# A change to a kernel

A Trainium2 kernel in Tile. Each change is traced through the code before it is run; then its result is given, and at the end why.

## The inputs

From the reference program:

~~~python
D_MODEL = 2048
BATCH = 1
SEQ = 256
DEPTH = 1
GRID_W = 64
CTX_LEN = 256
EPS = 1e-6
MLA_HEADS = 8
MLA_NOPE = 128
MLA_ROPE = 64
MLA_V = 128
MLA_Q_RANK = 512
MLA_KV_RANK = 512
MLA_SCALE = (MLA_NOPE + MLA_ROPE) ** -0.5
ROPE_BASE = 10000.0
NA_HEADS = 4
NA_HEAD_DIM = 128
NA_KH = 8
NA_KW = 16
NA_SCALE = NA_HEAD_DIM ** -0.5
FN_GROUPS = 4
FN_CH = 128
MLA_WIDTH = MLA_HEADS * MLA_V
NA_WIDTH = NA_HEADS * NA_HEAD_DIM
FN_WIDTH = FN_GROUPS * FN_CH
MIX_WIDTH = MLA_WIDTH + NA_WIDTH + FN_WIDTH
IN_SPLITS = (MLA_Q_RANK, MLA_KV_RANK, MLA_ROPE, NA_WIDTH, NA_WIDTH, NA_WIDTH, FN_WIDTH)
IN_COLS = sum(IN_SPLITS)
D_FF = 5632
CONV_W = 3
Q_BLOCK = 128
kernel_name = 'hybrid_mla_natten_fnet_convffn_prefix'
_drawn_inputs = setup_inputs
def setup_inputs(seed: int = 0) -> dict:
    key = jax.random.key(seed)
    ks = jax.random.split(key, 24)
    D = D_MODEL
    def nrm(k, shape, scale):
        return jax.random.normal(k, shape, jnp.float32) * scale
    return {
        'x': nrm(ks[0], (BATCH, SEQ, D), 1.0),
        'c': nrm(ks[1], (BATCH, D), 1.0),
        'ctx': nrm(ks[2], (BATCH, CTX_LEN, D), 1.0),
        'c_ctx': nrm(ks[3], (D,), 1.0),
        'w_mod': nrm(ks[4], (DEPTH, D, 6 * D), D ** -0.5),
        'b_mod': nrm(ks[5], (DEPTH, 6 * D), 0.02),
        'g_attn': 1.0 + nrm(ks[6], (DEPTH, D), 0.02),
        'g_ffn': 1.0 + nrm(ks[7], (DEPTH, D), 0.02),
        'w_in': nrm(ks[8], (DEPTH, D, IN_COLS), D ** -0.5),
        'g_q': 1.0 + nrm(ks[9], (DEPTH, MLA_Q_RANK), 0.02),
        'w_uq': nrm(ks[10], (DEPTH, MLA_Q_RANK, MLA_HEADS * (MLA_NOPE + MLA_ROPE)), MLA_Q_RANK ** -0.5),
        'g_kv': 1.0 + nrm(ks[11], (DEPTH, MLA_KV_RANK), 0.02),
        'w_ukv': nrm(ks[12], (DEPTH, MLA_KV_RANK, MLA_HEADS * (MLA_NOPE + MLA_V)), MLA_KV_RANK ** -0.5),
        'na_rpb': nrm(ks[13], (DEPTH, NA_HEADS, 2 * NA_KH - 1, 2 * NA_KW - 1), 0.1),
        'w_fnet': nrm(ks[14], (DEPTH, FN_GROUPS, FN_CH, FN_CH), FN_CH ** -0.5),
        'w_out': nrm(ks[15], (DEPTH, MIX_WIDTH, D), MIX_WIDTH ** -0.5),
        'w_up': nrm(ks[16], (DEPTH, D, 2 * D_FF), D ** -0.5),
        'conv_w': nrm(ks[17], (DEPTH, CONV_W, 2 * D_FF), CONV_W ** -0.5),
        'conv_b': nrm(ks[18], (DEPTH, 2 * D_FF), 0.02),
        'w_down': nrm(ks[19], (DEPTH, D_FF, D), D_FF ** -0.5),
        'g_final': 1.0 + nrm(ks[20], (D,), 0.02),
    }
def setup_inputs(seed=0):
    import zlib
    import numpy as np
    out = dict(_drawn_inputs(seed))
    spreads = {}
    factors = {'g_attn': 8.0,
     'g_ffn': 3.832,
     'g_q': 8.0,
     'g_kv': 8.0,
     'na_rpb': 8.0,
     'conv_b': 4.87,
     'g_final': 2.891}
    for name, (base, spread) in spreads.items():
        noise = np.random.default_rng([zlib.crc32(name.encode()), seed]).standard_normal(out[name].shape)
        drawn = base * np.exp(spread * noise) if base else spread * noise
        out[name] = __import__('jax').numpy.asarray(drawn.astype(out[name].dtype))
    for name, factor in factors.items():
        out[name] = (out[name] * factor).astype(out[name].dtype)
    return out
~~~

## The kernel

This version passes the check below. Parts that the changes do not touch are left out, as marked.

~~~python
from contextlib import ExitStack
import concourse.bass as bass
import concourse.tile as tile
from concourse import mybir
from concourse._compat import with_exitstack
F32 = mybir.dt.float32
F32R = mybir.dt.float32r
AF = mybir.ActivationFunctionType
ALU = mybir.AluOpType
AX = mybir.AxisListType
PSUM = bass.MemoryType.PSUM
P = 128
D = 2048
KT = 16
SEQ = 256
CTX = 256
EPS = 1e-6
MLA_SCALE = 192 ** -0.5
# ... lines 19 to 24 stand in the diff
for _n, _w in (("ident", 128), ("sel", 2), ("c2", 32), ("c1", 16), ("bm1", 64), ("ga", 32), ("gq", 4),
               ("gkv", 4), ("gffn", 16), ("bsh2", 16), ("bsc2", 16), ("conv", 352)):
    SM[_n] = (_o, _o + _w)
    _o += _w
SM_W = _o
@with_exitstack
def block_kernel(ctx: ExitStack, tc: tile.TileContext, a, out):
    nc = tc.nc
    act, dve, pe, pool, sync = nc.scalar, nc.vector, nc.tensor, nc.gpsimd, nc.sync
    const = ctx.enter_context(tc.tile_pool(name="const", bufs=1))
    sp = ctx.enter_context(tc.tile_pool(name="sp", bufs=1))
    pp = ctx.enter_context(tc.tile_pool(name="pp", bufs=1, space=PSUM))
    cnt = [0]
    def nm(s):
# ... lines 39 to 47 stand in the diff
        return sp.tile([P, w], F32, tag="ty", bufs=24, name=nm(s), padded_shape=None) if False else sp.tile(
            [P, w], F32, tag=f"ty{8 if w <= 8 else 32}", bufs=16 if w <= 8 else 3, name=nm(s))
    def bank(s="ps"):
        return pp.tile([P, 512], F32, tag="ps", bufs=8, name=nm(s))
    sm = const.tile([P, SM_W], F32, name="sm")
    act.dma_start(sm, a["small"])
    def smv(n):
        lo, hi = SM[n]
        return sm[:, lo:hi]
    ident = smv("ident")
    rope = const.tile([P, 2, SEQ], F32, name="rope")
    act.dma_start(rope, a["rope"])
    ones_r = const.tile([P, P], F32R, name="ones_r")
    dve.memset(ones_r.bitcast(F32), 1.0)
    ones = const.tile([P, P], F32, name="ones")
    dve.memset(ones, 1.0)
    mhalf = const.tile([P, 8], F32, name="mhalf")
    dve.memset(mhalf, -0.5)
    cs = const.tile([P, KT, 32], F32, name="cs")
    dve.memset(cs, 0.0)
    act.activation(cs[:, :, 0:2], smv("c2").rearrange("p (k j) -> p k j", j=2), AF.Silu)
    c1 = const.tile([P, KT], F32, name="c1")
    act.activation(c1, smv("c1"), AF.Silu)
    def rstd(dst, ssq, n):
        w = ssq.shape[-1]
        v = tiny(w, "v")
        dve.tensor_scalar(v, ssq, 1.0 / n, EPS, ALU.mult, ALU.add)
        pool.tensor_tensor(dst, v, mhalf[:, :w], ALU.pow)
    def mm3(ps, lH, lL, rH, rL, first, last, skip=False):
        pe.matmul(ps, lH, rH, start=first, stop=False, skip_group_check=skip)
        pe.matmul(ps, lH, rL, start=False, stop=False, skip_group_check=skip)
        pe.matmul(ps, lL, rH, start=False, stop=last, skip_group_check=skip)
    def split(H, L, src, scale=None):
        if scale is None:
            act.copy(H, src)
            dve.tensor_tensor(L, src, H.bitcast(F32), ALU.subtract)
        else:
            act.activation(H, src, AF.Identity, bias=0.0, scale=scale)
            dve.scalar_tensor_tensor(L, src, scale, H.bitcast(F32), ALU.mult, ALU.subtract)
    order = []
# ... lines 88 to 95 stand in the diff
        order += [("u", 2 * j + s) for j in range(lo, lo + n) for s in range(2)]
        order += [("d", (lo // 4 + q) * 4 + nb) for nb in range(4) for q in range(n // 4)]
    src = {"m": ("wm1", 2048), "A": ("wA", 1536), "V": ("wV", 2048), "B": ("wB", 2048), "F": ("wF", 2048),
# ... lines 99 to 169 stand in the diff
                    dve.tensor_tensor(gt[:, col : col + 512], ps, gt[:, col : col + 512], ALU.add)
                else:
                    for j in range(4):
                        kt = col // 128 + j
                        junk = b1((P, P), s="junk")
                        o = 0 if kind == "sh" else 1
                        dve.scalar_tensor_tensor(junk, ps[:, j * 128 : (j + 1) * 128], 1.0, ident, ALU.mult, ALU.mult,
                                                 accum_out=b2v[:, o, kt : kt + 1])
                yield
    m2 = mod2()
    m2_done = [0]
    def fill(n):
        for _ in range(n):
            try:
                next(m2)
                m2_done[0] += 1
            except StopIteration:
                return
    def fill_to(n):
        fill(max(0, n - m2_done[0]))
    xT = [b8([P, 4, 512], s="xT") for _ in range(4)]
    ssx = const.tile([P, 4], F32, name="ssx")
    rx = const.tile([P, 4], F32, name="rx")
    xt = []
    for t in range(4):
        x_ = b8([P, D], s="x")
        act.dma_start(x_, (a["x"] if t < 2 else a["ctx"])[(t % 2) * P : (t % 2 + 1) * P, :])
        xt.append(x_)
    for t in range(4):
        junk = b8([P, D], s="junk")
        act.activation(junk, xt[t], AF.Square, accum_out=ssx[:, t : t + 1])
        rstd(rx[:, t : t + 1], ssx[:, t : t + 1], D)
        dve.tensor_scalar(xt[t], xt[t], rx[:, t : t + 1], None, ALU.mult)
    for kt in range(KT):
        ps = bank()
        for t in range(4):
# ... lines 206 to 218 stand in the diff
                          tile_position=(0, 32 * k))
        sb = b2(s="part")
        act.copy(sb, part)
        return sb
    def mod1_sel(g, sb):
        ps = bank("sel")
        for s in range(4):
            pe.matmul(ps[:, 2 * s : 2 * s + 2], sb[:, s * P : (s + 1) * P], smv("sel"), start=True, stop=True)
        t = tiny(8, "mt")
        tv = t.rearrange("p (s j) -> p s j", j=2)
        dve.tensor_tensor(tv, ps[:, 0:8].rearrange("p (s j) -> p s j", j=2), bm1[:, g], ALU.add)
        dve.scalar_tensor_tensor(tv[:, 2:4], tv[:, 2:4], 1.0, ga[:, g], ALU.add, ALU.mult)
        for s in range(2):
            kt = 2 * g + s
            m = kt // 4
            if hx[m] is None:
                hx[m] = b8([P, 2, 4, SEQ], F32R, s="hx")
                hc[m] = b8([P, 2, 4, SEQ], F32R, s="hc")
            for j, hh in enumerate((hx, hc)):
                xs = xT[m][:, kt % 4, j * SEQ : (j + 1) * SEQ]
                A, B = tv[:, 2 + s, j : j + 1], tv[:, s, j : j + 1]
                H, L = hh[m][:, 0, kt % 4, :], hh[m][:, 1, kt % 4, :]
                h32 = b1(s="h32")
                dve.tensor_scalar(h32, xs, A, B, ALU.mult, ALU.add)
                act.activation(H, xs, AF.Identity, bias=B, scale=A)
                dve.tensor_tensor(L, h32, H.bitcast(F32), ALU.subtract)
    def hsl(hh, kt, lo=0, n=SEQ):
# ... lines 246 to 256 stand in the diff
        sb = mod1_mm(g)
        if g:
            g1(g - 1)
        mod1_sel(g, sb)
    g1(7)
    knH, knL = b8([P, 4, 512], F32R, s="knH"), b8([P, 4, 512], F32R, s="knL")
    ckv = b8([P, 4, 512], s="ckv")
    ssk = const.tile([P, 512], F32, name="ssk")
    def ckv_evac(i, ps):
        act.copy(ckv[:, i, :], ps)
        if i == 0:
            act.activation(ssk, ps, AF.Square)
# ... lines 269 to 283 stand in the diff
                mm3(ps[:, SEQ:], lH, lL, *hsl(hc, kt), first=False, last=(kt == KT - 1), skip=True)
# ... lines 285 to 298 stand in the diff
        split(vnH[:, i, :], vnL[:, i, :], ps)
    for i in range(2):
# ... lines 301 to 307 stand in the diff
        sw, r = b1(s="sw"), b1(s="rr")
        dve.stream_shuffle(sw, ps, SWAP16)
        dve.tensor_tensor(r, ps, rope[:, 0, :], ALU.mult)
        dve.tensor_tensor(sw, sw, rope[:, 1, :], ALU.mult)
        dve.tensor_tensor(r, r, sw, ALU.add)
        split(H, L, r)
    ps = bank()
# ... lines 315 to 327 stand in the diff
            pe.matmul(ps[:, 2 * t : 2 * t + 2], ssk[:, t * P : (t + 1) * P], ones[:, 0:2], start=True, stop=True)
        v, r = tiny(8, "kvv"), tiny(8, "kvr")
        dve.tensor_copy(v, ps[:, 0:8])
        rstd(r, v, 512)
        ps = bank()
        for t in range(4):
            dg = b1((P, P), s="dg")
            dve.tensor_scalar(dg, ident, r[:, 2 * t : 2 * t + 1], None, ALU.mult)
            pe.matmul(ps[:, t * P : (t + 1) * P], ones, dg, start=True, stop=True)
        kvH, kvL = b8([P, 4, 512], F32R, s="kvH"), b8([P, 4, 512], F32R, s="kvL")
        gkv = smv("gkv")
        for i in range(4):
# ... lines 340 to 361 stand in the diff
        for k in range(4):
            pe.transpose(ps[:, k * P : (k + 1) * P], e[:, k * P : (k + 1) * P], ident)
        pv = ps.rearrange("p (k q) -> p k q", k=4)
        split(PT[:, 0, :, qt * P : (qt + 1) * P], PT[:, 1, :, qt * P : (qt + 1) * P], pv)
    def pv_stage(PT, vH, vL, head, m, j):
        ps = bank()
        for k in range(4):
# ... lines 369 to 417 stand in the diff
        pe.matmul(ps[:, 2 * t : 2 * t + 2], ssq[:, t * P : (t + 1) * P], ones[:, 0:2], start=True, stop=True)
    vq, rqq = tiny(4, "vq"), tiny(4, "rqq")
# ... lines 420 to 542 stand in the diff
    B2 = const.tile([P, KT], F32, name="B2")
    dve.tensor_tensor(B2, b2v[:, 0, :], smv("bsh2"), ALU.add)
    dve.tensor_tensor(A2, b2v[:, 1, :], smv("bsc2"), ALU.add)
    dve.scalar_tensor_tensor(A2, A2, 1.0, smv("gffn"), ALU.add, ALU.mult)
    s2, r2 = tiny(2, "s2"), tiny(2, "r2")
    dve.tensor_reduce(s2, ss2, AX.X, ALU.add)
    rstd(r2, s2, D)
    h2 = [b8([P, 2, 4, SEQ], F32R, s="h2") for _ in range(4)]
    xn = [b8([P, D], s="xn") for _ in range(2)]
    for t in range(2):
        dve.tensor_scalar(xn[t], x2[t], r2[:, t : t + 1], None, ALU.mult)
    for kt in range(KT):
        ps = bank()
        for t in range(2):
            pe.transpose(ps[:, t * P : (t + 1) * P], xn[t][:, kt * P : (kt + 1) * P], ident)
        H, L = h2[kt // 4][:, 0, kt % 4, :], h2[kt // 4][:, 1, kt % 4, :]
        h32 = b1(s="h32")
        dve.tensor_scalar(h32, ps[:, :SEQ], A2[:, kt : kt + 1], B2[:, kt : kt + 1], ALU.mult, ALU.add)
        act.copy(H, h32)
        dve.tensor_tensor(L, h32, H.bitcast(F32), ALU.subtract)
    conv = smv("conv").rearrange("p (j f) -> p j f", f=4)
    gfin = b8([P, D], s="gfin")
    act.dma_start(gfin, a["gfin"][0:1, :].broadcast_to((P, D)))
    ss3 = const.tile([P, 2, 4], F32, name="ss3")
# ... lines 567 to 576 stand in the diff
            t = b1(s="cv")
            act.activation(t, ps[:, :SEQ], AF.Identity, bias=c[:, 3:4], scale=c[:, 1:2])
            dve.scalar_tensor_tensor(t[:, 1:], ps[:, : SEQ - 1], c[:, 0:1], t[:, 1:], ALU.mult, ALU.add)
# ... lines 580 to 586 stand in the diff
        pend = None
        for j in range(lo, lo + n):
            v = up(j)
            if pend is not None:
                i, pv = pend
                split(at[i // 4][:, 0, i % 4, :], at[i // 4][:, 1, i % 4, :], pv)
            pend = (j - lo, v)
            fill(3)
        i, pv = pend
        split(at[i // 4][:, 0, i % 4, :], at[i // 4][:, 1, i % 4, :], pv)
        if ci == 0:
            fill_to(8 * 18)
        last = ci == len(chunks) - 1
# ... lines 600 to 617 stand in the diff
    dve.tensor_reduce(s3, ss3, AX.X, ALU.add)
    rstd(r3, s3, D)
    for t in range(2):
        for i in range(2):
            c0 = i * 1024
            dve.scalar_tensor_tensor(x2[t][:, c0 : c0 + 1024], x2[t][:, c0 : c0 + 1024], r3[:, t : t + 1],
                                     gfin[:, c0 : c0 + 1024], ALU.mult, ALU.mult)
            sync.dma_start(out[t * P : (t + 1) * P, c0 : c0 + 1024], x2[t][:, c0 : c0 + 1024])
def _layout(i):
    import numpy as np
    f32 = np.float32
    cat, cont = np.concatenate, np.ascontiguousarray
    def vec(v):
        return v.reshape(-1, P).T
    def tiles_k(w, k):
        K, N = w.shape
        return cont(w.reshape(K // (k * P), k, P, N).transpose(0, 2, 1, 3)).reshape(K // (k * P), P, k * N)
    def tiles_n(w):
        K, N = w.shape
        return cont(w.reshape(K // P, P, N // P, P).transpose(2, 1, 0, 3)).reshape(N // P, P, K)
    d = {}
    d["x"], d["ctx"] = cont(i["x"][0]), cont(i["ctx"][0])
    wm = i["w_mod"][0]
# ... lines 641 to 647 stand in the diff
    d["wA"] = tiles_k(cat([w[:, 1600:2112], w[:, 512:768]], axis=1), 2)
    kr = w[:, 1024:1088]
    d["wB"] = tiles_n(cat([w[:, 768:1024], kr, kr, w[:, 1088:1600], w[:, 0:512]], axis=1))
    d["wV"] = tiles_k(w[:, 2112:2624], 4)
    d["wF"] = tiles_k(w[:, 2624:3136], 4)
    uq = i["w_uq"][0].reshape(512, 4, 2, 192)
    uq = cat([uq[..., :128].reshape(512, 4, 256), uq[..., 128:].reshape(512, 4, 128)], axis=2)
    d["uq"] = cat([tiles_k(uq[:, p], 4) for p in range(4)], axis=0)
    ukv = i["w_ukv"][0].reshape(512, 8, 256)
    uk = ukv[:, :, :128].reshape(512, 4, 256)
    uv = ukv[:, :, 128:].reshape(512, 2, 512)
    d["uk"] = cat([tiles_k(uk[:, p], 4) for p in range(4)], axis=0)
    d["uv"] = cat([tiles_k(uv[:, p], 4) for p in range(2)], axis=0)
    wo = i["w_out"][0].reshape(4, 512, 4, 512)[np.array([2, 3, 0, 1])].reshape(2048, 4, 512)
    d["wo"] = cat([tiles_k(wo[:, n], 4) for n in range(4)], axis=0)
    wu = i["w_up"][0].reshape(D, 2, N_FF, P).transpose(0, 2, 1, 3).reshape(D, 2 * N_FF * P)
# ... lines 664 to 668 left out
    st = np.clip(wi - 8, 0, 48)
    ci = np.arange(64)
    rel = ci[None, :] - wi[:, None] + 15
    inside = (ci[None, :] >= st[:, None]) & (ci[None, :] < st[:, None] + 16)
    idx = np.where(inside, rel, 31)
    rp = cat([i["na_rpb"][0], np.full((4, 15, 1), NEG, f32)], axis=2)[:, 4:11]
    d["T"] = cont(rp[:, :, idx].transpose(2, 0, 1, 3)).reshape(64, 4, 448)
    pos = np.arange(SEQ)
    fr = 10000.0 ** (-np.arange(16) / 16.0)
    ang = np.zeros((64, SEQ))
    for dd in range(64):
        ang[dd] = (pos // 64 if dd < 32 else pos % 64) * fr[dd % 16]
    sg = np.where(np.arange(64) % 32 < 16, -1.0, 1.0)[:, None]
    rope = np.stack([np.cos(ang), np.sin(ang) * sg], axis=1)
    d["rope"] = np.concatenate([rope, rope], axis=0).astype(f32)
    n = np.arange(256)
    t256 = 2 * np.pi * ((n[:, None] * n[None, :]) % 256) / 256.0
    m = np.arange(128)
# ... lines 687 to 694 stand in the diff
    c, cc = i["c"][0], i["c_ctx"]
    def two(v):
        return cat([v[..., None], v[..., None]], axis=-1)
    b1 = cat([bm[:2048].reshape(8, 2, P), bm[2048:4096].reshape(8, 2, P)], axis=1)
    bm1 = two(b1.transpose(2, 0, 1)).reshape(P, 64)
    ga = two(i["g_attn"][0].reshape(8, 2, P).transpose(2, 0, 1)).reshape(P, 32)
    cv = cat([i["conv_w"][0], i["conv_b"][0][None]], axis=0).reshape(4, 2, N_FF, P).transpose(3, 2, 1, 0).reshape(P, 352)
    d["small"] = cat([
        np.eye(P, dtype=f32), sel, cat([vec(c)[..., None], vec(cc)[..., None]], axis=2).reshape(P, 32), vec(c), bm1, ga,
        vec(i["g_q"][0]), vec(i["g_kv"][0]), vec(i["g_ffn"][0]), vec(bm[6144:8192]), vec(bm[8192:10240]), cv], axis=1)
    return d
def kernel(**inputs):
    import numpy as np
# ... lines 708 to 722 left out
~~~

## The check

Each version is built for the chip and then run in the instruction-level simulator with its race detector on. The run must end, and the outputs must be finite and agree with the reference within bounds. A version can fail by a data race, a semaphore race, a deadlock, NaN or inf, wrong values, a read of memory that it has not written, or a refusal by the build. The simulator fills memory that was never written with NaN and refuses most reads of bytes that still belong to an earlier tile. Tile gives a tile its slot at its first write; tiles of one tag take their slots in the order in which the code first writes them, while other ready work may be reordered; a deadlock over slots is found when the kernel is built.

## Change 1, to the kernel above

~~~diff
--- before.py
+++ after.py
@@ -19,6 +19,8 @@
 NA_SCALE = 128 ** -0.5
 NEG = -1.0e30
 N_FF = 44
+DMA_AHEAD = 2
+FB, FN, FA, FO = 4, 3, 4, 3
 SWAP16 = [(i + 16) % 32 for i in range(32)]
 SM = {}
 _o = 0
@@ -39,9 +41,9 @@
         cnt[0] += 1
         return f"{s}_{cnt[0]}"
     def b8(shape, dt=F32, s="b8"):
-        return sp.tile(shape, dt, tag="b8", bufs=18, name=nm(s))
+        return sp.tile(shape, dt, tag="b8", bufs=16, name=nm(s))
     def b2(shape=(P, 512), dt=F32, s="b2"):
-        return sp.tile(list(shape), dt, tag="b2", bufs=4, name=nm(s))
+        return sp.tile(list(shape), dt, tag="b2", bufs=7, name=nm(s))
     def b1(shape=(P, 256), dt=F32, s="b1"):
         return sp.tile(list(shape), dt, tag="b1", bufs=8, name=nm(s))
     def tiny(w, s="ty"):
@@ -88,8 +90,8 @@
     for g in range(8):
         order += [("m", g, q) for q in range(4)] + [("A", g)]
     order += [("V", i) for i in range(4)] + [("B", i) for i in range(3)]
-    order += [("B", i) for i in range(3, 7)] + [("B", i) for i in range(7, 11)] + [("F", i) for i in range(4)]
-    order += [("uv", 0), ("uq", 0), ("uk", 0), ("uq", 1), ("uk", 1), ("uv", 1), ("uq", 2), ("uk", 2), ("uq", 3), ("uk", 3)]
+    order += [("B", i) for i in range(3, 11)] + [("F", i) for i in range(4)]
+    order += [("uq", 0), ("uk", 0), ("uv", 0), ("uq", 1), ("uk", 1), ("uq", 2), ("uk", 2), ("uv", 1), ("uq", 3), ("uk", 3)]
     order += [("o", i) for i in range(16)]
     chunks = [(0, 12), (12, 12), (24, 12), (36, 8)]
     for lo, n in chunks:
@@ -99,71 +101,63 @@
            "uq": ("uq", 1536), "uk": ("uk", 1024), "uv": ("uv", 2048), "o": ("wo", 2048), "u": ("wup", 2048),
            "d": ("wdn", 2048)}
     raws, hls = {}, {}
+    look = [4]
+    quarters = [(key, i) for key in order if key[0] != "m" for i in range(4)]
     st = [0, 0]
-    def emit_dma():
-        if st[0] >= len(order):
-            return
-        key = order[st[0]]
-        name, w = src[key[0]]
-        idx = key[1] * 4 + key[2] if key[0] == "m" else key[1]
-        raw = b8([P, 2048], s="raw")
-        sync.dma_start(raw[:, :w], a[name][idx])
-        raws[key] = raw
-        st[0] += 1
-    def emit_split():
-        if st[1] >= len(order):
-            return
-        key = order[st[1]]
-        while key not in raws:
-            emit_dma()
-        st[1] += 1
-        if key[0] == "m":
-            return
-        raw = raws.pop(key)
-        hs = src[key[0]][1] // 2
-        hl = []
-        for i in range(2):
-            t = sp.tile([P, 2, 1024], F32R, tag="hl", bufs=3, name=nm("hl"))
-            split(t[:, 0, :hs], t[:, 1, :hs], raw[:, i * hs : (i + 1) * hs])
-            hl.append(t)
-        hls[key] = hl
-    def get(key, dma_ahead=3, ahead=1):
-        i = order.index(key)
-        while st[1] <= min(i + ahead, len(order) - 1):
-            if st[1] > i and order[st[1]][0] == "m":
+    def quarter():
+        return sp.tile([P, 2, 512], F32R, tag="hl", bufs=6, name=nm("hl"))
+    def emit_dma(upto):
+        while st[0] <= min(upto, len(order) - 1):
+            key = order[st[0]]
+            name, w = src[key[0]]
+            idx = key[1] * 4 + key[2] if key[0] == "m" else key[1]
+            raw = b8([P, 2048], s="raw")
+            sync.dma_start(raw[:, :w], a[name][idx])
+            raws[key] = raw
+            st[0] += 1
+    def raw_tile(key, ahead):
+        emit_dma(order.index(key) + ahead)
+        return raws.pop(key)
+    def take(key, i):
+        n = quarters.index((key, i))
+        while st[1] <= min(n + look[0], len(quarters) - 1):
+            k, q = quarters[st[1]]
+            if st[1] > n and order[order.index(k) - 1][0] == "m" and q == 0:
                 break
-            emit_split()
-        while st[0] <= min(i + dma_ahead, len(order) - 1):
-            emit_dma()
-        return raws.pop(key) if key[0] == "m" else hls.pop(key)
+            emit_dma(order.index(k) + DMA_AHEAD)
+            hs = src[k[0]][1] // 4
+            t = quarter()
+            split(t[:, 0, :hs], t[:, 1, :hs], raws[k][:, q * hs : (q + 1) * hs])
+            hls[k, q] = t
+            if q == 3:
+                raws.pop(k)
+            st[1] += 1
+        return hls.pop((key, i))
+    def take4(key):
+        return [take(key, i) for i in range(4)]
     b2v = const.tile([P, 2, KT], F32, name="b2v")
     gates = {}
-    def gate_tile(i):
-        t = b8([P, D], s="gate")
-        act.dma_start(t, a["bgate"][i : i + 1, :].broadcast_to((P, D)))
-        return t
     def mod2():
-        for blk in range(8):
+        for blk in (2, 3, 4, 5, 0, 1, 6, 7):
             acc = sp.tile([P, 1024], F32, tag="acc", bufs=1, name=nm("acc"))
             kind = ("g", "sh", "sc", "g")[blk // 2]
+            for kt in range(KT):
+                w = sp.tile([P, 1024], F32, tag="wm2", bufs=3, name=nm("wm2"))
+                pool.dma_start(w, a["wm2"][blk * 16 + kt])
+                if kt == 0:
+                    dve.tensor_scalar(acc, w, c1[:, 0:1], None, ALU.mult)
+                else:
+                    dve.scalar_tensor_tensor(acc, w, c1[:, kt : kt + 1], acc, ALU.mult, ALU.add)
+                yield
             if kind == "g" and blk % 2 == 0:
-                gates[blk // 6] = gate_tile(blk // 6)
-            for t in range(8):
-                w = b8([P, 2, 1024], s="wm2")
-                pool.dma_start(w, a["wm2"][blk * 8 + t].rearrange("p (k n) -> p k n", k=2))
-                for k in range(2):
-                    kt = 2 * t + k
-                    if kt == 0:
-                        dve.tensor_scalar(acc, w[:, k, :], c1[:, 0:1], None, ALU.mult)
-                    else:
-                        dve.scalar_tensor_tensor(acc, w[:, k, :], c1[:, kt : kt + 1], acc, ALU.mult, ALU.add)
-                    yield
-            hl = b8([P, 2, 1024], F32R, s="acchl")
-            split(hl[:, 0, :], hl[:, 1, :], acc)
+                gates[blk // 6] = b8([P, D], s="gate")
+                act.dma_start(gates[blk // 6], a["bgate"][blk // 6 : blk // 6 + 1, :].broadcast_to((P, D)))
             for h in range(2):
+                hl = quarter()
+                split(hl[:, 0, :], hl[:, 1, :], acc[:, h * 512 : (h + 1) * 512])
                 ps = bank()
-                pe.matmul(ps, ones_r, hl[:, 0, h * 512 : (h + 1) * 512], start=True, stop=False)
-                pe.matmul(ps, ones_r, hl[:, 1, h * 512 : (h + 1) * 512], start=False, stop=True)
+                pe.matmul(ps, ones_r, hl[:, 0, :], start=True, stop=False)
+                pe.matmul(ps, ones_r, hl[:, 1, :], start=False, stop=True)
                 col = (blk % 2) * 1024 + h * 512
                 if kind == "g":
                     gt = gates[blk // 6]
@@ -206,13 +200,14 @@
             pe.transpose(ps[:, t * P : (t + 1) * P], xt[t][:, kt * P : (kt + 1) * P], ident)
         (act.copy if kt % 2 else dve.tensor_copy)(xT[kt // 4][:, kt % 4, :], ps)
     hx, hc = [None] * 4, [None] * 4
+    wt = {}
     bm1 = smv("bm1").rearrange("p (g s j) -> p g s j", g=8, s=4)
     ga = smv("ga").rearrange("p (g s j) -> p g s j", g=8, s=2)
     accs = [bank(f"g1_{i}") for i in range(6)]
     def mod1_mm(g):
         part = bank("part")
         for q in range(4):
-            w = get(("m", g, q), dma_ahead=6)
+            w = raw_tile(("m", g, q), 6)
             w = w.rearrange("p (k n) -> p k n", k=4)
             for k in range(4):
                 pe.matmul(part[32 * k : 32 * k + 32, :], cs[:, 4 * q + k, :], w[:, k, :], start=(q == 0), stop=(q == 3),
@@ -246,11 +241,13 @@
         t = hh[kt // 4]
         return t[:, 0, kt % 4, lo : lo + n], t[:, 1, kt % 4, lo : lo + n]
     def g1(g):
-        hl = get(("A", g))
         for k in range(2):
             kt = 2 * g + k
             for i in range(6):
-                lH, lL = hl[k][:, 0, i * P : (i + 1) * P], hl[k][:, 1, i * P : (i + 1) * P]
+                if i % 3 == 0:
+                    w = take(("A", g), 2 * k + i // 3)
+                c0 = (i % 3) * P
+                lH, lL = w[:, 0, c0 : c0 + P], w[:, 1, c0 : c0 + P]
                 mm3(accs[i][:, :SEQ], lH, lL, *hsl(hx, kt), first=(kt == 0), last=(kt == KT - 1), skip=True)
                 mm3(accs[i][:, SEQ:], lH, lL, *hsl(hc, kt), first=False, last=(kt == KT - 1), skip=True)
     for g in range(8):
@@ -269,15 +266,16 @@
         else:
             sq = b2(s="sq")
             act.activation(sq, ps, AF.Square)
-            pool.tensor_tensor(ssk, ssk, sq, ALU.add)
+            dve.tensor_tensor(ssk, ssk, sq, ALU.add)
     for i in range(4):
         split(knH[:, i, :], knL[:, i, :], accs[i])
     for i in range(2):
         ckv_evac(i, accs[4 + i])
-    def proj_T(key, ps, both):
-        hl = get(key)
-        for kt in range(KT):
-            t, k = hl[kt // 8], kt % 8
+    def proj_T(key, ps, both, part=None):
+        for kt in range(*((0, KT), (0, KT // 2), (KT // 2, KT))[0 if part is None else part + 1]):
+            k = kt % 4
+            if k == 0:
+                t = take(key, kt // 4)
             lH, lL = t[:, 0, k * P : (k + 1) * P], t[:, 1, k * P : (k + 1) * P]
             mm3(ps[:, :SEQ], lH, lL, *hsl(hx, kt), first=(kt == 0), last=(kt == KT - 1), skip=True)
             if both:
@@ -285,14 +283,14 @@
     def proj_N(kind, toks):
         pss = [bank() for _ in toks]
         for q in range(4):
-            hl = get((kind, q))
             for k in range(4):
                 kt = 4 * q + k
-                t, kk = hl[k // 2], k % 2
-                rH, rL = t[:, 0, kk * 512 : (kk + 1) * 512], t[:, 1, kk * 512 : (kk + 1) * 512]
+                t = take((kind, q), k)
+                rH, rL = t[:, 0, :], t[:, 1, :]
                 for ps, (hh, tt) in zip(pss, toks):
                     lH, lL = hsl(hh, kt, tt * P, P)
                     mm3(ps, lH, lL, rH, rL, kt == 0, kt == KT - 1)
+            fill(FB)
         return pss
     vnH, vnL = b8([P, 4, 512], F32R, s="vnH"), b8([P, 4, 512], F32R, s="vnL")
     for i, ps in enumerate(proj_N("V", [(hx, 0), (hx, 1), (hc, 0), (hc, 1)])):
@@ -301,7 +299,7 @@
         ps = bank()
         proj_T(("B", i), ps, True)
         ckv_evac(2 + i, ps)
-        fill(4)
+        fill(FB)
     krH = const.tile([P, 512], F32R, name="krH")
     krL = const.tile([P, 512], F32R, name="krL")
     def rope_T(ps, H, L):
@@ -315,13 +313,7 @@
     proj_T(("B", 2), ps, True)
     rope_T(ps[:, :SEQ], krH[:, :SEQ], krL[:, :SEQ])
     split(krH[:, SEQ:], krL[:, SEQ:], ps[:, SEQ:])
-    fill(4)
-    qn = b8([P, 2, 4, SEQ], F32R, s="qn")
-    for i in range(4):
-        ps = bank()
-        proj_T(("B", 3 + i), ps, False)
-        split(qn[:, 0, i, :], qn[:, 1, i, :], ps[:, :SEQ])
-        fill(3)
+    fill(FB)
     def kv_norm():
         ps = bank()
         for t in range(4):
@@ -340,22 +332,27 @@
             dve.scalar_tensor_tensor(ckv[:, i, :], ckv[:, i, :], gkv[:, i : i + 1], ps, ALU.mult, ALU.mult)
             split(kvH[:, i, :], kvL[:, i, :], ckv[:, i, :])
         return kvH, kvL
+    qn = b8([P, 2, 4, SEQ], F32R, s="qn")
+    for i in range(4):
+        ps = bank()
+        proj_T(("B", 3 + i), ps, False)
+        split(qn[:, 0, i, :], qn[:, 1, i, :], ps[:, :SEQ])
+        fill(FB)
     mix = [None] * 4
     def mixt(m):
         if mix[m] is None:
             mix[m] = b8([P, 2, 4, SEQ], F32R, s="mix")
         return mix[m]
-    def softmax_T(S, width, PT, qt, scale_ap=None, scale=1.0):
-        mx, sm_, rs = tiny(1, "mx"), tiny(1, "sm"), tiny(1, "rs")
+    def softmax(S, e, scale_ap=None):
+        mx, total, inv = tiny(1, "mx"), tiny(1, "sm"), tiny(1, "rs")
         dve.tensor_reduce(mx, S, AX.X, ALU.max)
         if scale_ap is None:
-            dve.tensor_scalar(mx, mx, -scale, None, ALU.mult)
+            dve.tensor_scalar(mx, mx, -1.0, None, ALU.mult)
         else:
             dve.tensor_scalar(mx, mx, scale_ap, -1.0, ALU.mult, ALU.mult)
-        e = b2(s="e")
-        act.activation(e, S, AF.Exp, bias=mx, scale=scale if scale_ap is None else scale_ap, accum_out=sm_)
-        dve.reciprocal(rs, sm_)
-        dve.tensor_scalar(e, e, rs, None, ALU.mult)
+        act.activation(e, S, AF.Exp, bias=mx, scale=1.0 if scale_ap is None else scale_ap, accum_out=total)
+        dve.reciprocal(inv, total)
+        dve.tensor_scalar(e, e, inv, None, ALU.mult)
         return e
     def pt_stage(e, PT, qt):
         ps = bank()
@@ -369,49 +366,85 @@
             mm3(ps[:, :SEQ], vH[:, k, head * P : (head + 1) * P], vL[:, k, head * P : (head + 1) * P], PT[:, 0, k, :],
                 PT[:, 1, k, :], k == 0, k == 3)
         split(mixt(m)[:, 0, j, :], mixt(m)[:, 1, j, :], ps[:, :SEQ])
-    T = b8([P, 2, 4, SEQ], s="T")
-    for qt in range(2):
-        for r in range(2):
-            lo = (3 - (2 * qt + r)) * 64
-            act.dma_start(T[r * 64 : (r + 1) * 64, qt, :, :], a["T"][:, :, lo : lo + 256])
+    cq = b8([P, 2, 4, SEQ], F32R, s="cq")
+    ssq = const.tile([P, SEQ], F32, name="ssq")
+    gq = smv("gq")
+    def cq_unit(i, part):
+        if part == 0:
+            wt["cq"] = bank()
+        ps = wt["cq"]
+        proj_T(("B", 7 + i), ps, False, part)
+        if part == 0:
+            return
+        if i == 0:
+            act.activation(ssq, ps[:, :SEQ], AF.Square)
+        else:
+            sq = b1(s="sqq")
+            act.activation(sq, ps[:, :SEQ], AF.Square)
+            dve.tensor_tensor(ssq, ssq, sq, ALU.add)
+        split(cq[:, 0, i, :], cq[:, 1, i, :], ps[:, :SEQ], gq[:, i : i + 1])
     def na_scores(h):
         es = []
+        T = b2((P, 2, SEQ), s="T")
+        for qt in range(2):
+            for r in range(2):
+                lo = (3 - (2 * qt + r)) * 64
+                sync.dma_start(T[r * 64 : (r + 1) * 64, qt, :], a["T"][:, h, lo : lo + 256])
         for qt in range(2):
             ps = bank()
             mm3(ps, qn[:, 0, h, qt * P : (qt + 1) * P], qn[:, 1, h, qt * P : (qt + 1) * P], knH[:, h, :], knL[:, h, :],
                 True, True)
             s = b2(s="S")
-            dve.scalar_tensor_tensor(s[:, :SEQ], ps[:, :SEQ], NA_SCALE, T[:, qt, h, :], ALU.mult, ALU.add)
+            dve.scalar_tensor_tensor(s[:, :SEQ], ps[:, :SEQ], NA_SCALE, T[:, qt, :], ALU.mult, ALU.add)
             act.activation(s[:, SEQ:], ps[:, SEQ:], AF.Copy, bias=0.0, scale=NA_SCALE)
-            es.append(softmax_T(s, 512, None, qt))
+            es.append(softmax(s, s))
         return es
-    def na_out(h, es):
+    es = na_scores(0)
+    for j in range(4):
+        nxt = na_scores(j + 1) if j < 3 else None
+        cq_unit(j, 0)
         PT = b8([P, 2, 4, SEQ], F32R, s="PT")
         for qt in range(2):
             pt_stage(es[qt], PT, qt)
-        pv_stage(PT, vnH, vnL, h, 2, h)
-    cq = b8([P, 2, 4, SEQ], F32R, s="cq")
-    ssq = const.tile([P, SEQ], F32, name="ssq")
-    gq = smv("gq")
-    def cq_proj(i):
-        ps = bank()
-        proj_T(("B", 7 + i), ps, False)
-        if i == 0:
-            act.activation(ssq, ps[:, :SEQ], AF.Square)
-        else:
-            sq = b1(s="sqq")
-            act.activation(sq, ps[:, :SEQ], AF.Square)
-            pool.tensor_tensor(ssq, ssq, sq, ALU.add)
-        split(cq[:, 0, i, :], cq[:, 1, i, :], ps[:, :SEQ], gq[:, i : i + 1])
-    es = na_scores(0)
-    kvH = kvL = None
-    for i in range(4):
-        cq_proj(i)
-        fill(3)
-        na_out(i, es)
-        if i < 3:
-            es = na_scores(i + 1)
+        cq_unit(j, 1)
+        pv_stage(PT, vnH, vnL, j, 2, j)
+        es = nxt
+        fill(FN)
+    fn = {}
+    def fn_prep():
+        t = b8([P, 1792], s="dft")
+        act.dma_start(t, a["dft"])
+        fn["cs"], fn["w"] = b8([P, 2, 1024], F32R, s="cs"), b8([P, 2, 768], F32R, s="cw")
+        split(fn["w"][:, 0, :], fn["w"][:, 1, :], t[:, 1024:])
+        split(fn["cs"][:, 0, :], fn["cs"][:, 1, :], t[:, :1024])
+    def fn_m():
+        w = fn["w"]
+        M = fn["M"] = b8([P, 2, 2, 512], F32R, s="M")
+        for i in range(2):
+            ps = bank()
+            c0 = i * 128
+            mm3(ps, w[:, 0, c0 : c0 + 128], w[:, 1, c0 : c0 + 128], w[:, 0, 256:], w[:, 1, 256:], True, True)
+            split(M[:, 0, i, :], M[:, 1, i, :], ps)
+    def fn_dft(g):
+        cs_ = fn["cs"]
+        ps = bank()
+        for t in range(2):
+            mm3(ps, f[:, 0, t, g * P : (g + 1) * P], f[:, 1, t, g * P : (g + 1) * P], cs_[:, 0, t * 512 : (t + 1) * 512],
+                cs_[:, 1, t * 512 : (t + 1) * 512], t == 0, t == 1)
+        AB = fn[g] = b8([P, 2, 512], F32R, s="AB")
+        split(AB[:, 0, :], AB[:, 1, :], ps)
+    def fn_out(g):
+        M, AB = fn["M"], fn[g]
+        ps = bank()
+        for i in range(2):
+            mm3(ps[:, :SEQ], M[:, 0, i, g * P : (g + 1) * P], M[:, 1, i, g * P : (g + 1) * P],
+                AB[:, 0, i * SEQ : (i + 1) * SEQ], AB[:, 1, i * SEQ : (i + 1) * SEQ], i == 0, i == 1)
+        split(mixt(3)[:, 0, g, :], mixt(3)[:, 1, g, :], ps[:, :SEQ])
     kvH, kvL = kv_norm()
+    fn_prep()
+    f = b8([P, 2, 2, 512], F32R, s="f")
+    for i, ps in enumerate(proj_N("F", [(hx, 0), (hx, 1)])):
+        split(f[:, 0, i, :], f[:, 1, i, :], ps)
     rq = const.tile([P, 2], F32, name="rq")
     ps = bank()
     for t in range(2):
@@ -420,123 +453,120 @@
     dve.tensor_copy(vq, ps[:, 0:4])
     rstd(rqq, vq, 512)
     dve.tensor_scalar(rq, rqq.rearrange("p (t j) -> p t j", j=2)[:, :, 0], MLA_SCALE, None, ALU.mult)
-    dft = b8([P, 1280], s="dft")
-    act.dma_start(dft, a["dft"])
-    wfn = b2(s="wfn")
-    act.dma_start(wfn, a["wfn"])
-    fH, fL = b8([P, 2, 512], F32R, s="fH"), b8([P, 2, 512], F32R, s="fL")
-    for i, ps in enumerate(proj_N("F", [(hx, 0), (hx, 1)])):
-        split(fH[:, i, :], fL[:, i, :], ps)
-    dH, dL = b8([P, 1280], F32R, s="dH"), b8([P, 1280], F32R, s="dL")
-    split(dH, dL, dft)
-    wf = b8([P, 2, 512], F32R, s="wf")
-    split(wf[:, 0, :], wf[:, 1, :], wfn)
-    M = b8([P, 2, 2, 512], F32R, s="M")
-    for i in range(2):
-        ps = bank()
-        c0 = 1024 + i * 128
-        mm3(ps, dH[:, c0 : c0 + 128], dL[:, c0 : c0 + 128], wf[:, 0, :], wf[:, 1, :], True, True)
-        split(M[:, 0, i, :], M[:, 1, i, :], ps)
-    for g in range(4):
-        ps = bank()
-        for t in range(2):
-            mm3(ps, fH[:, t, g * P : (g + 1) * P], fL[:, t, g * P : (g + 1) * P], dH[:, t * 512 : (t + 1) * 512],
-                dL[:, t * 512 : (t + 1) * 512], t == 0, t == 1)
-        AB = b8([P, 2, 512], F32R, s="AB")
-        split(AB[:, 0, :], AB[:, 1, :], ps)
-        ps = bank()
-        for i in range(2):
-            mm3(ps[:, :SEQ], M[:, 0, i, g * P : (g + 1) * P], M[:, 1, i, g * P : (g + 1) * P],
-                AB[:, 0, i * SEQ : (i + 1) * SEQ], AB[:, 1, i * SEQ : (i + 1) * SEQ], i == 0, i == 1)
-        split(mixt(3)[:, 0, g, :], mixt(3)[:, 1, g, :], ps[:, :SEQ])
-        fill(2)
-    vt = {}
-    def v_proj(hh):
-        hl = get(("uv", hh))
-        vH, vL = b8([P, 4, 512], F32R, s="vH"), b8([P, 4, 512], F32R, s="vL")
-        for t in range(4):
+    vt, qh, kh = {}, {}, {}
+    def v_proj(hh, ts):
+        if 0 in ts:
+            wt[hh] = take4(("uv", hh))
+            vt[hh] = b8([P, 4, 512], F32R, s="vH"), b8([P, 4, 512], F32R, s="vL")
+        hl, (vH, vL) = wt[hh], vt[hh]
+        for t in ts:
             ps = bank()
             for k in range(4):
-                w, kk = hl[k // 2], k % 2
-                mm3(ps, kvH[:, k, t * P : (t + 1) * P], kvL[:, k, t * P : (t + 1) * P],
-                    w[:, 0, kk * 512 : (kk + 1) * 512], w[:, 1, kk * 512 : (kk + 1) * 512], k == 0, k == 3)
+                mm3(ps, kvH[:, k, t * P : (t + 1) * P], kvL[:, k, t * P : (t + 1) * P], hl[k][:, 0, :], hl[k][:, 1, :],
+                    k == 0, k == 3)
             split(vH[:, t, :], vL[:, t, :], ps)
-        vt[hh] = (vH, vL)
-    def mla_qk(p):
-        hl = get(("uq", p))
-        qh = b8([P, 2, 3, SEQ], F32R, s="qh")
-        for i in range(3):
+    def q_proj(p):
+        hl = take4(("uq", p))
+        q = qh[p] = b8([P, 2, 3, SEQ], F32R, s="qh")
+        for i in (2, 0, 1):
             ps = bank()
             for k in range(4):
-                w, c0 = hl[k // 2], (k % 2) * 384 + i * 128
+                w, c0 = hl[k], i * 128
                 mm3(ps[:, :SEQ], w[:, 0, c0 : c0 + 128], w[:, 1, c0 : c0 + 128], cq[:, 0, k, :], cq[:, 1, k, :],
                     k == 0, k == 3)
             if i < 2:
-                split(qh[:, 0, i, :], qh[:, 1, i, :], ps[:, :SEQ])
+                split(q[:, 0, i, :], q[:, 1, i, :], ps[:, :SEQ])
             else:
-                rope_T(ps[:, :SEQ], qh[:, 0, 2, :], qh[:, 1, 2, :])
-        hl = get(("uk", p))
-        kh = b8([P, 2, 2, 512], F32R, s="kh")
-        for i in range(2):
+                rope_T(ps[:, :SEQ], q[:, 0, 2, :], q[:, 1, 2, :])
+    def k_proj(p, i):
+        if i == 0:
+            wt["k"] = take4(("uk", p))
+            kh[p] = b8([P, 2, 2, 512], F32R, s="kh")
+        hl = wt["k"]
+        ps = bank()
+        for k in range(4):
+            w, c0 = hl[k], i * 128
+            mm3(ps, w[:, 0, c0 : c0 + 128], w[:, 1, c0 : c0 + 128], kvH[:, k, :], kvL[:, k, :], k == 0, k == 3)
+        split(kh[p][:, 0, i, :], kh[p][:, 1, i, :], ps)
+    def mla_scores(h):
+        p, i = h // 2, h % 2
+        q, kk = qh[p], kh[p]
+        es = []
+        for qt in range(2):
             ps = bank()
-            for k in range(4):
-                w, c0 = hl[k // 2], (k % 2) * 256 + i * 128
-                mm3(ps, w[:, 0, c0 : c0 + 128], w[:, 1, c0 : c0 + 128], kvH[:, k, :], kvL[:, k, :], k == 0, k == 3)
-            split(kh[:, 0, i, :], kh[:, 1, i, :], ps)
-        return qh, kh
-    def mla_scores(p, qk):
-        qh, kh = qk
-        es = []
-        for i in range(2):
-            for qt in range(2):
-                ps = bank()
-                qs = slice(qt * P, (qt + 1) * P)
-                mm3(ps, qh[:, 0, i, qs], qh[:, 1, i, qs], kh[:, 0, i, :], kh[:, 1, i, :], True, False)
-                hs = slice(64 * i, 64 * i + 64)
-                mm3(ps, qh[hs, 0, 2, qs], qh[hs, 1, 2, qs], krH[hs, :], krL[hs, :], False, True)
-                es.append(softmax_T(ps, 512, None, qt, scale_ap=rq[:, qt : qt + 1]))
+            qs = slice(qt * P, (qt + 1) * P)
+            mm3(ps, q[:, 0, i, qs], q[:, 1, i, qs], kk[:, 0, i, :], kk[:, 1, i, :], True, False)
+            hs = slice(64 * i, 64 * i + 64)
+            mm3(ps, q[hs, 0, 2, qs], q[hs, 1, 2, qs], krH[hs, :], krL[hs, :], False, True)
+            es.append(softmax(ps, b2(s="e"), rq[:, qt : qt + 1]))
         return es
-    def mla_out(p, es):
-        for i in range(2):
-            PT = b8([P, 2, 4, SEQ], F32R, s="PT")
-            for qt in range(2):
-                pt_stage(es[2 * i + qt], PT, qt)
-            h = 2 * p + i
-            pv_stage(PT, *vt[h // 4], h % 4, h // 4, h % 4)
-    v_proj(0)
-    prev = None
-    for p in range(4):
-        if p == 2:
-            v_proj(1)
-        qk = mla_qk(p)
-        es = mla_scores(p, qk)
-        fill(4)
-        if prev is not None:
-            mla_out(p - 1, prev)
-        prev = es
-    mla_out(3, prev)
-    fill_to(36)
+    wo_ps = {}
+    def wo_unit(nb, q, ks=range(4)):
+        if q == 0:
+            wo_ps[nb] = [bank() for _ in range(2)]
+        m = mix[(2, 3, 0, 1)[q]]
+        for k in ks:
+            w = take(("o", nb * 4 + q), k)
+            for t in range(2):
+                mm3(wo_ps[nb][t], m[:, 0, k, t * P : (t + 1) * P], m[:, 1, k, t * P : (t + 1) * P],
+                    w[:, 0, :], w[:, 1, :], q == 0 and k == 0, q == 3 and k == 3)
+    look[0] = 2
+    fn_m()
+    q_proj(0)
+    fn_dft(0)
+    k_proj(0, 0)
+    fn_out(0)
+    fn_dft(1)
+    fill(2)
+    k_proj(0, 1)
+    es = mla_scores(0)
+    fn_out(1)
+    fn_dft(2)
+    fill(2)
+    v_proj(0, [0])
+    fn_out(2)
+    fn_dft(3)
+    v_proj(0, [1])
+    fn_out(3)
+    nop = [lambda: None]
+    dense = [
+        (nop, [lambda: v_proj(0, [2, 3])]),
+        ([lambda: q_proj(1), lambda: k_proj(1, 0), lambda: k_proj(1, 1)], [lambda: q_proj(2)]),
+        ([lambda: k_proj(2, 0), lambda: k_proj(2, 1)], [lambda: v_proj(1, [0])]),
+        ([lambda: v_proj(1, [1])], [lambda: v_proj(1, [2])]),
+        ([lambda: v_proj(1, [3])], [lambda: q_proj(3)]),
+        ([lambda: k_proj(3, 0), lambda: k_proj(3, 1)], [lambda: wo_unit(0, 0)]),
+        (nop, [lambda: wo_unit(0, 1)]),
+        ([lambda: wo_unit(0, 2, [0, 1])], [lambda: wo_unit(0, 2, [2, 3])]),
+    ]
+    for h in range(8):
+        for d in dense[h][0]:
+            d()
+        nxt = mla_scores(h + 1) if h < 7 else None
+        PT = b8([P, 2, 4, SEQ], F32R, s="PT")
+        for qt in range(2):
+            pt_stage(es[qt], PT, qt)
+        for d in dense[h][1]:
+            d()
+        pv_stage(PT, *vt[h // 4], h % 4, h // 4, h % 4)
+        es = nxt
+        fill(FA)
+    look[0] = 4
     x2 = [b8([P, D], s="x2") for _ in range(2)]
     for t in range(2):
         act.dma_start(x2[t], a["x"][t * P : (t + 1) * P, :])
     ss2 = const.tile([P, 2, 4], F32, name="ss2")
     for nb in range(4):
-        pss = [bank() for _ in range(2)]
         for q in range(4):
-            hl = get(("o", nb * 4 + q))
-            qq = (2, 3, 0, 1)[q]
-            for k in range(4):
-                w, kk = hl[k // 2], k % 2
-                for t in range(2):
-                    mm3(pss[t], mix[qq][:, 0, k, t * P : (t + 1) * P], mix[qq][:, 1, k, t * P : (t + 1) * P],
-                        w[:, 0, kk * 512 : (kk + 1) * 512], w[:, 1, kk * 512 : (kk + 1) * 512],
-                        q == 0 and k == 0, q == 3 and k == 3)
-            fill(5)
+            if nb or q == 3:
+                wo_unit(nb, q)
+            fill(FO)
+        pss = wo_ps[nb]
         for t in range(2):
             c0 = nb * 512
             tm = b2(s="tm")
             dve.tensor_tensor(tm, pss[t], gates[0][:, c0 : c0 + 512], ALU.mult)
-            pool.tensor_tensor(x2[t][:, c0 : c0 + 512], x2[t][:, c0 : c0 + 512], tm, ALU.add)
+            dve.tensor_tensor(x2[t][:, c0 : c0 + 512], x2[t][:, c0 : c0 + 512], tm, ALU.add)
             act.activation(tm, x2[t][:, c0 : c0 + 512], AF.Square, accum_out=ss2[:, t, nb : nb + 1])
     fill_to(6 * 18)
     A2 = const.tile([P, KT], F32, name="A2")
@@ -567,10 +597,11 @@
     def up(j):
         cv = []
         for s in range(2):
-            hl = get(("u", 2 * j + s))
             ps = bank()
             for kt in range(KT):
-                w, k = hl[kt // 8], kt % 8
+                k = kt % 4
+                if k == 0:
+                    w = take(("u", 2 * j + s), kt // 4)
                 mm3(ps[:, :SEQ], w[:, 0, k * P : (k + 1) * P], w[:, 1, k * P : (k + 1) * P], *hsl(h2, kt), kt == 0,
                     kt == KT - 1)
             c = conv[:, 2 * j + s, :]
@@ -580,7 +611,7 @@
             dve.scalar_tensor_tensor(t[:, : SEQ - 1], ps[:, 1:SEQ], c[:, 2:3], t[:, : SEQ - 1], ALU.mult, ALU.add)
             cv.append(t)
         act.activation(cv[0], cv[0], AF.Silu)
-        pool.tensor_tensor(cv[0], cv[0], cv[1], ALU.mult)
+        dve.tensor_tensor(cv[0], cv[0], cv[1], ALU.mult)
         return cv[0]
     for ci, (lo, n) in enumerate(chunks):
         at = [b8([P, 2, 4, SEQ], F32R, s="act") for _ in range(n // 4)]
@@ -600,18 +631,17 @@
         for nb in range(4):
             pss = [bank() for _ in range(2)]
             for q in range(n // 4):
-                hl = get(("d", (lo // 4 + q) * 4 + nb))
                 for k in range(4):
-                    w, kk = hl[k // 2], k % 2
+                    w = take(("d", (lo // 4 + q) * 4 + nb), k)
                     for t in range(2):
                         mm3(pss[t], at[q][:, 0, k, t * P : (t + 1) * P], at[q][:, 1, k, t * P : (t + 1) * P],
-                            w[:, 0, kk * 512 : (kk + 1) * 512], w[:, 1, kk * 512 : (kk + 1) * 512],
+                            w[:, 0, :], w[:, 1, :],
                             q == 0 and k == 0, q == n // 4 - 1 and k == 3)
             for t in range(2):
                 c0 = nb * 512
                 tm = b2(s="tm")
                 dve.tensor_tensor(tm, pss[t], gates[1][:, c0 : c0 + 512], ALU.mult)
-                (dve if last else pool).tensor_tensor(x2[t][:, c0 : c0 + 512], x2[t][:, c0 : c0 + 512], tm, ALU.add)
+                dve.tensor_tensor(x2[t][:, c0 : c0 + 512], x2[t][:, c0 : c0 + 512], tm, ALU.add)
                 if last:
                     act.activation(tm, x2[t][:, c0 : c0 + 512], AF.Square, accum_out=ss3[:, t, nb : nb + 1])
     s3, r3 = tiny(2, "s3"), tiny(2, "r3")
@@ -641,7 +671,7 @@
     sh = wm[:, :2048].reshape(4, 4, P, 8, 1, 256)
     sc = wm[:, 2048:4096].reshape(4, 4, P, 8, 1, 256)
     d["wm1"] = cont(cat([sh, sc], axis=4).transpose(3, 0, 2, 1, 4, 5)).reshape(32, P, 2048)
-    d["wm2"] = cont(wm[:, 4096:].reshape(8, 2, P, 8, 1024).transpose(3, 0, 2, 1, 4)).reshape(64, P, 2048)
+    d["wm2"] = cont(wm[:, 4096:].reshape(KT, P, 8, 1024).transpose(2, 0, 1, 3)).reshape(128, P, 1024)
     bm = i["b_mod"][0]
     d["bgate"] = cat([bm[4096:6144].reshape(1, 2048), bm[10240:].reshape(1, 2048)], axis=0)
     w = i["w_in"][0]
@@ -687,8 +717,8 @@
     t128 = 2 * np.pi * ((m[:, None] * m[None, :]) % 128) / 128.0
     CS = np.concatenate([np.cos(t256), np.sin(t256)], axis=1).reshape(2, P, 512).transpose(1, 0, 2).reshape(P, 1024)
     k = 1.0 / np.sqrt(256.0 * 128.0)
-    d["dft"] = np.concatenate([CS, np.cos(t128) * k, -np.sin(t128) * k], axis=1).astype(f32)
-    d["wfn"] = cont(i["w_fnet"][0].transpose(1, 0, 2)).reshape(P, 512)
+    CS = np.concatenate([CS, np.cos(t128) * k, -np.sin(t128) * k], axis=1).astype(f32)
+    d["dft"] = cat([CS, cont(i["w_fnet"][0].transpose(1, 0, 2)).reshape(P, 512)], axis=1)
     sel = np.zeros((P, 2), f32)
     for q in range(4):
         sel[32 * q, 0] = sel[32 * q + 1, 1] = 1.0
~~~

### Trace

**Step 1. The hunks.**
- Constants: `DMA_AHEAD = 2`, `FB, FN, FA, FO = 4, 3, 4, 3`.
- Tag `b8` goes from 18 to 16 slots, `b2` from 4 to 7.
- `order`: B merged; uq/uk/uv reordered so that `uv1` follows `uk2`.
- Loader: `hl` becomes 6 slots of `[P, 2, 512]`. `take` splits up to `n + look[0]`; `take4` takes a whole key.
- `mod2`: block order (2,3,4,5,0,1,6,7), new tag `wm2` (3 slots), gate tile made late, `quarter()` from `hl` for the acc split.
- `g1`, `proj_T`, `proj_N`, `up`, the down projection: quarter indexing. Several adds move from `pool` to `dve`.
- NA, FNet and MLA stages are interleaved; `look[0] = 2` around MLA; `wo_unit` is pulled forward.
- Host: `wm2` is (128, P, 1024), `dft` is 1792 wide and absorbs `wfn`.

**Step 2. Space, in bytes per partition.**
- `b8` 16×8192 = 131072; `b2` 7×2048 = 14336; `b1` 8192; `hl` 6×4096 = 24576; `acc` 4096; `wm2` 12288; tiny 16×32 = 512. No width above 8 is used.
- Constants, padded to 32: 2752 (`sm`, 682 words), 2048 (`rope`), 1024 (both ones), 32, 2048 (`cs`), 64, 128, 64, 2048 (`ssk`), 4096 (`krH`, `krL`), 1024 (`ssq`), 224 for the small ones: 15552.
- The sum is 210624. The Trainium skill's SBUF page gives about 208 KiB usable, 212992. It fits by about 2368.

**Step 3. Host layouts.** `wm2` index `blk * 16 + kt` matches `transpose(2, 0, 1, 3)` of (KT, P, 8, 1024). In `dft`, 0:1024 is CS, 1024:1280 the two cosine/sine blocks, 1280:1792 the weights. `w[:, 0, 256:]` in `fn_m` is 512 wide and starts at column 1280. These are consistent.

**Step 4. Quarter indices.** `wA` is 1536 wide, so `hs` = 384; row k has 768 columns, and quarter `2 * k + i // 3` with `c0 = (i % 3) * P` addresses it. `wB` quarters hold four 128-column blocks, matching `kt // 4`, `kt % 4`. `uq` quarters are 384, `uk` 256, `uv` and `o` 512. All match.

**Step 5. `b8` at the end of mod1: do 16 slots suffice?** At `raw_tile(("m", 7, 3), 6)`, index 38, raws are emitted through 44. Live are hx 4, hc 4, xT[3], raw A6, and raws 38 to 43: 16. Raw 44 needs a seventeenth. The matmuls on raw 38 come later in code, but they depend only on that raw, `cs` and `part`, whose bank was first written at q=0. They can run ahead and free raw 38, so this closes.

**Step 6. `b8` in MLA.** At h=3 with PT: kvH/kvL 2, cq 1, vt[0] 2, vt[1] 2, mix 3, qh[2] and kh[2] 2, raws uq3, uk3, o0 3, PT 1: exactly 16. After `pv_stage`, vt[0] and PT free three, so the gate tile fits.

**Step 7. `hl` with `look = 2`.** `take4` at n holds n..n+3, and `take(key, 3)` splits through n+5: six tiles, all slots. The question is whether anything else calls `quarter()` while a `take4` group is held. `mod2` does, at calls 17 and 18 of each block of 18 (16 kt yields, then two h yields).

**Step 8. Counting the fills.**
- `proj_N("V")`: the `fill(FB)` stands in the q loop, 4×4 = 16.
- B0, B1, B2: 28 in total. The qn loop: 44.
- NA loop, 4×`FN`: 56. `proj_N("F")`: 72, exactly four blocks.
- `fill(2)` between `k_proj(0, 0)` and `k_proj(0, 1)`: calls 73, 74, positions 1 and 2 of block five. Six `hl` tiles are held there (uk0 and two ahead), but no quarter is asked for. This one is harmless.
- The second `fill(2)`: 76.
- `fill(FA)`: h=0 ends at 80, h=1 at 84, h=2 at 88 (position 16). At h=3 the calls are 89 to 92, positions 17, 18, 1, 2. Calls 89 and 90 each execute `hl = quarter()`.

**Step 9. What holds `hl` at call 89?** `dense[2]` ends with `v_proj(1, [0])`, which does `wt[hh] = take4(("uv", hh))`: uv1 quarters 0..3. Its last take splits uq3 quarters 0 and 1. Later readers are:
- `dense[3]`: `v_proj(1, [1])` and `v_proj(1, [2])`, no take.
- `dense[4]`: `v_proj(1, [3])`, which reads all four uv1 quarters, then `q_proj(3)`, which reads uq3.

Both in `dense[4]` are after the fill of h=3. All six slots therefore belong to tiles with accesses still to come, and call 89 needs a seventh.

**Step 10. Can `v_proj(1, [3])` run ahead, as in step 5?** It begins with `ps = bank()`, a new tile of tag `ps`. Call 89's own `ps = bank()` is first written by `pe.matmul(ps, ones_r, hl[:, 0, :], ...)`, and this stands earlier in the code. Tiles of one tag are first written in code order, so `v_proj(1, [3])` cannot write its bank until call 89's matmul has written its own. That matmul needs the split into the new `hl` tile, which needs a slot, which needs `v_proj(1, [3])` to finish with a uv1 quarter. `q_proj(3)` sits behind the same bank order. Eight banks do not help, because it is the order that blocks. The cycle is closed.

**Step 11. Other places.** At calls 107 and 108 (h=7) only two lookahead quarters are held. In `proj_N("F")`, four lookahead tiles plus one quarter fit in six. With `look = 4` in the output and FFN stages, quarters are released one at a time. The moved `dve` adds have SBUF operands starting at partition 0. `softmax(s, s)` is in place elementwise.

**Step 12. Weighing.** Values, layouts and space hold. The cycle over `hl` slots and `ps` order at the fifth `mod2` block's end follows from fixed counts, independent of timing. The forecast is a deadlock found at build time.

Verdict before the run: it deadlocks (chance of passing: 10 in 100).

### Result

The version deadlocked.

~~~text
DeadlockException: Deadlock detected!
Tile wm2_725_4347 (needed by I-4348, InstDMACopy from kernel.py::146) is waiting for a slot of tag 'wm2' of pool 'sp' (bufs=3); all of that tag's slots are held by wm2_695_4194, wm2_696_4197, wm2_724_4344.
Tile acc_694_4193 (needed by I-4196, InstTensorScalarPtr from kernel.py::148) is waiting for a slot of tag 'acc' of pool 'sp' (bufs=1); all of that tag's slots are held by acc_538_3426.
Tile hl_690_4179 (needed by I-4180, InstTensorCopy from kernel.py::84) is waiting for a slot of tag 'hl' of pool 'sp' (bufs=6); all of that tag's slots are held by hl_642_3943, hl_643_3946, hl_660_4027, hl_661_4030, hl_663_4035, hl_664_4038.
If the tiles on a line above must be live at the same time, raise bufs= for their tag or give some of them another tag.
  line 749, in kernel: with _tile.TileContext(nc) as tc:
~~~

## Trying a fix

Steps 8 to 10 found this. `hl_690` is the `quarter()` of call 89; the six holders are the four `uv1` and two `uq3` quarters, `hl_642` to `hl_664`. `acc_694` and `wm2_725` queue behind it. With `FA` at 3, calls 89 and 90 move behind `q_proj(3)`.

~~~diff
--- before.py
+++ after.py
@@ -21,5 +21,5 @@
 N_FF = 44
 DMA_AHEAD = 2
-FB, FN, FA, FO = 4, 3, 4, 3
+FB, FN, FA, FO = 4, 3, 3, 3
 SWAP16 = [(i + 16) % 32 for i in range(32)]
 SM = {}
~~~

From 76 the counts become 79, 82, 85, 88 at h=3 and 91 at h=4, where only two `uk3` quarters are held. The head loop ends at 100; calls 107 and 108 fall in the output stage before `gates[0]` is read, and 148 calls cover all 144. Space is unchanged, and `b8` has room for the later gate. The remaining risk is a second fault that the deadlock hid, such as a race or another slot cycle. Chance of passing: 81 in 100.

The patched version passed the check.

The run confirms that calls 89 and 90, now at h=4, find free slots, and that no second fault showed; the patched version was not run on a chip. The patch cures the fault. It gives up one `mod2` call per head, so eight calls move from the head loop into the output stage. `mod2` still borrows from `hl`, so the cure rests on call counts: `quarter()` inside `mod2` is the place to mend for good.

## Why change 1 failed

The rule comes from the stated Tile model: a tile gets its slot at its first write, and tiles of one tag are first written in code order. A later reader that is otherwise ready may still run ahead and free the slot, as in step 5, unless it must first write a tile of a tag in which an earlier tile is itself held up by the wait for that slot. The `ps` link is inferred. Before the change the split tile came from another tag, `hl = b8([P, 2, 1024], F32R, s="acchl")`, so `mod2` asked nothing of `hl`.

On a chip. The build stops while the instructions are being ordered, so no program exists and nothing reaches a chip.

The trace in hindsight. The forecast was right. Steps 8 to 10 decided it: the call counts, the six held tiles and the bank order. Recounted, one detail is false: step 9 lets the last take of uv1 split uq3 quarters 0 and 1, but with `look[0] = 2` its third take splits quarter 0 and its last splits quarter 1. The six held tiles are the same. The result settles the tag, the holders and the block. The patched version bears out the count, since moving calls 89 and 90 past `q_proj(3)` was enough. Step 10's `ps` order rests on the first-write rule; the message names no `ps` tile, so that link stays inferred.

To carry over. When a background generator shares a tag with a group of tiles held across its calls, count its calls to the one that allocates, add the held group and the lookahead, and compare with `bufs`. Then check whether a reader that would free a slot first writes a tile of another tag after the generator's own.
